# A change to a kernel

A Trainium2 kernel in raw Bass. Each change is traced through the code before it is run; then its result is given, and at the end why.

## The inputs

From the reference program:

~~~python
D_MODEL = 1024
BATCH = 1
SEQ = 256
DEPTH = 2
D_MIX = 2 * D_MODEL
CONV_WIDTH = 4
EPS = 1e-6
N_ADA = 6
SSD_INNER = D_MIX // 2
SSD_HEADDIM = 64
SSD_HEADS = SSD_INNER // SSD_HEADDIM
SSD_GROUPS = 2
SSD_HPG = SSD_HEADS // SSD_GROUPS
SSD_STATE = 128
SSD_CHUNK = 128
SSD_CONV_DIM = SSD_INNER + 2 * SSD_GROUPS * SSD_STATE
HG_WIDTH = D_MIX // 4
HG_EXPAND = 128
HG_HEADS = HG_WIDTH // HG_EXPAND
HG_CHUNK = 64
LRU_WIDTH = D_MIX // 4
LRU_BLOCKS = 8
LRU_BLOCK_W = LRU_WIDTH // LRU_BLOCKS
LRU_C = 8.0
N_EXPERTS = 64
TOP_K = 8
N_EXPERT_GROUPS = 8
E_PER_GROUP = N_EXPERTS // N_EXPERT_GROUPS
TOPK_GROUPS = 4
D_EXPERT = 256
D_SHARED = 256
ROUTED_SCALE = 2.5
MASK_SCORE = -1.0e4
MOE_BLOCK = 256
IN_SIZES = (SSD_INNER, SSD_CONV_DIM, SSD_HEADS, HG_WIDTH, HG_WIDTH, HG_WIDTH, HG_WIDTH, LRU_WIDTH, LRU_WIDTH)
IN_SPLITS = tuple(int(s) for s in np.cumsum(IN_SIZES)[:-1])
D_IN = int(sum(IN_SIZES))
kernel_name = 'hybrid_ssd_hgrn2_rglru_moe_adaln'
~~~

The reference program's inputs, by name, type and shape:

~~~text
x: float32 [1, 256, 1024]
c: float32 [1, 1024]
ada_w: float32 [2, 1024, 6144]
ada_b: float32 [2, 6144]
norm_mix_w: float32 [2, 1024]
norm_ffn_w: float32 [2, 1024]
w_in: float32 [2, 1024, 5648]
ssd_conv_w: float32 [2, 4, 1536]
ssd_conv_b: float32 [2, 1536]
ssd_dt_bias: float32 [2, 16]
ssd_a_log: float32 [2, 16]
ssd_d: float32 [2, 16]
ssd_norm_w: float32 [2, 1024]
hg_lower_bounds: float32 [2, 512]
hg_norm_w: float32 [2, 512]
lru_conv_w: float32 [2, 4, 512]
lru_conv_b: float32 [2, 512]
lru_wa: float32 [2, 8, 64, 64]
lru_ba: float32 [2, 512]
lru_wx: float32 [2, 8, 64, 64]
lru_bx: float32 [2, 512]
lru_lambda: float32 [2, 512]
lru_norm_w: float32 [2, 512]
w_out: float32 [2, 2048, 1024]
router_w: float32 [2, 1024, 64]
router_bias: float32 [2, 64]
exp_gate: float32 [2, 64, 1024, 256]
exp_up: float32 [2, 64, 1024, 256]
exp_down: float32 [2, 64, 256, 1024]
sh_gate: float32 [2, 1024, 256]
sh_up: float32 [2, 1024, 256]
sh_down: float32 [2, 256, 1024]
final_norm_w: float32 [1024]
~~~

## The kernel

This version passes the check below. Parts that the changes do not touch are left out, as marked.

~~~python
import concourse.bass as bass
from concourse import mybir
from contextlib import ExitStack
fp32 = mybir.dt.float32
fp32r = mybir.dt.float32r
uint32 = mybir.dt.uint32
ALU = mybir.AluOpType
ACT = mybir.ActivationFunctionType
AXL = mybir.AxisListType
P = 128
L, T, D = 2, 256, 1024
TT = T // P
KD = D // P
EPS = 1e-6
SSD_IN, SSD_HEADS, SSD_HD, SSD_N = 1024, 16, 64, 128
CH_XBC = (SSD_IN + 4 * SSD_N) // P
HG_H = 4
LRU_J = 4
D_IN = 5648
C_Z, C_XBC, C_DT = 0, SSD_IN, SSD_IN + CH_XBC * P
C_HQ = C_DT + SSD_HEADS
C_HF, C_HV, C_HG, C_LG, C_LX = (C_HQ + 512 * i for i in range(1, 6))
KY = 16
E, DE = 64, 256
SCALE = 2.5
NEG = -1.0e30
RING = 9
W_COLS = ([C_XBC + 256 * i for i in range(6)] + [C_DT] + [C_HF, C_HF + 256, C_HQ, C_HQ + 256]
          + [C_Z + 256 * i for i in range(4)] + [C_LX, C_LX + 256, C_HV, C_HV + 256, C_LG, C_LG + 256,
                                                 C_HG, C_HG + 256])
N_W = len(W_COLS)
U_ADA_MIX = 0
U_W = U_ADA_MIX + 12
U_ADA_FFN = U_W + N_W
U_OUT = U_ADA_FFN + 12
U_MOE = U_OUT + 8 + 2
UNITS = U_MOE + 3 * (E + 1)
PADS = (U_OUT + 8, U_OUT + 9)
assert UNITS % RING == 0
(W_XBC, W_DT, W_HF, W_HQ, W_Z, W_LX, W_HV, W_LG, W_HG) = 0, 6, 7, 9, 11, 15, 17, 19, 21
DVE_UNITS = list(range(W_XBC, W_DT + 1)) + [W_LX, W_LX + 1]
W_BANKS = 3
R_CW, R_CB, R_LCW, R_LCB, R_BA, R_BX, R_LAM, R_LNW, R_HNW, R_SNW, R_LB, R_END = (
    0, 48, 60, 76, 80, 84, 88, 92, 96, 100, 108, 116)
LEVELS = 8
N_PE = U_OUT + 8
N_X = E + 1
X_IT = 3
def slot_of(u):
    return u % RING
def weight_of(u):
    return 0 if u in PADS else 32 if u >= U_MOE and (u - U_MOE) % 3 < 2 else 16
def filled(u):
    return sum(weight_of(q) for q in range(slot_of(u), u + 1, RING))
def per_layer(s):
    return sum(weight_of(q) for q in range(s, UNITS, RING))
def build(nc, a, out):
    ctx = ExitStack()
    with ctx:
        def sem(name):
            return ctx.enter_context(nc.semaphore(name))
        def sb(name, shape, dt=fp32, stack=ctx):
            return stack.enter_context(nc.sbuf_tensor(name, [P] + shape, dt))
        def bcast(ap, axis, n):
            shape = list(ap.shape)
            shape.insert(axis, n)
            return ap.unsqueeze(axis).broadcast_to(shape)
        ring = sb("ring", [RING, 2048])
        x = sb("x", [TT, D])
        ident = sb("ident", [P])
        tri = sb("tri", [P])
        neg = sb("neg", [P])
        ones = sb("ones", [P])
        lt8 = sb("lt8", [64])
        masks = sb("masks", [LEVELS, P], uint32)
        cact = sb("cact", [KD])
        craw = sb("craw", [KD])
        prow = sb("prow", [P])
# ... lines 79 to 82 left out
        gates = sb("gates", [2, D])
# ... lines 84 to 121 left out
        moe = ExitStack()
        xhi = sb("xhi", [KD, T], fp32r, moe)
        xlo = sb("xlo", [KD, T], fp32r, moe)
        h2T = sb("h2T", [KD, T], stack=moe)
        xn2 = sb("xn2", [TT, D], stack=moe)
        whi = [sb(f"whi{i}", [2048], fp32r, moe) for i in range(3)]
        wlo = [sb(f"wlo{i}", [2048], fp32r, moe) for i in range(3)]
        hTh = sb("hTh", [2, T], fp32r, moe)
        hTl = sb("hTl", [2, T], fp32r, moe)
        sg = sb("sg", [TT, DE], stack=moe)
        h = sb("h", [TT, DE], stack=moe)
        rw = sb("rw", [KD, E], stack=moe)
        sc = sb("sc", [TT, E], stack=moe)
        sel = sb("sel", [TT, E], stack=moe)
        rep = sb("rep", [TT, E], stack=moe)
        wts = sb("wts", [TT, E + 1], stack=moe)
        m8 = sb("m8", [TT, 8, 8], stack=moe)
        gsc = sb("gsc", [TT, 8], stack=moe)
        cmp_ = sb("cmp", [2, TT * 64], stack=moe)
        gm = sb("gm", [2, TT, 8], stack=moe)
        t8 = sb("t8", [TT, 8], stack=moe)
        wsum = sb("wsum", [2, TT], stack=moe)
        tmp2 = sb("tmp2", [512], stack=moe)
        moe.close()
        fin = ExitStack()
        fnw = sb("fnw", [D], stack=fin)
        xo = sb("xo", [TT, D], stack=fin)
        fin.close()
        pb = [ctx.enter_context(nc.psum_tensor(f"pb{i}", [P, 512], fp32)) for i in range(8)]
# ... lines 151 to 153 left out
        slots_taken = sem("slots_taken")
        layer_done = sem("layer_done")
        const_in = sem("const_in")
# ... lines 157 to 162 left out
        S = {n: sem(n) for n in SIGNALS}
        def ring_unit(u):
            return ring[:, slot_of(u), :]
        def wait_unit(eng, l, u, it=0):
            eng.wait_ge(full[slot_of(u)], l * per_layer(slot_of(u)) + filled(u) + it * weight_of(u))
        def wait_pe_unit(eng, l, u):
            eng.wait_ge(pe_unit, l * N_PE + u + 1)
        def wait_split(eng, l, j, n):
            eng.wait_ge(x_lo[j], l * N_X + (N_X + 1) + n)
        block = ctx.enter_context(nc.Block())
        @block.sync
        def _(sp):
            ada = a["ada_w"].rearrange("l (p k) (g c) -> l g p k c", p=P, g=6)
# ... lines 176 to 197 left out
            def pair_unit(l, u, src):
                slot_free(l, u)
                sp.dma_start(ring_unit(u).rearrange("p (k c) -> p k c", k=2), src).then_inc(full[slot_of(u)], 16)
            def expert_units(l, n, it, g, up, down):
                u = U_MOE + 3 * n
                for half in range(2):
                    slot_free(l, u + half, it)
                    dst, c = ring_unit(u + half), 1024 * half
                    sp.dma_start(dst[:, 0:1024], g[:, c:c + 1024]).then_inc(full[slot_of(u + half)], 16)
                    sp.dma_start(dst[:, 1024:2048], up[:, c:c + 1024]).then_inc(full[slot_of(u + half)], 16)
                slot_free(l, u + 2, it)
                sp.dma_start(ring_unit(u + 2).rearrange("p (k c) -> p k c", k=2),
                             down).then_inc(full[slot_of(u + 2)], 16)
            def routed(l, n, it=0):
                e = l * E + X_IT * it + (n - 1)
                expert_units(l, n, it, gate_w[e], up_w[e], down_w[e])
            for j in range(3):
                sp.sem_inc(x_lo[j], N_X)
            with sp.Fori(0, L) as l:
                for q in range(12):
# ... lines 218 to 231 left out
                    for n in range(1, X_IT + 1):
                        routed(l, n, it)
                routed(l, E)
            sp.wait_ge(fin_dve, 5)
            sp.dma_start(out.rearrange("b (t p) d -> p (b t) d", p=P), xo[:, :, :]).then_inc(out_sem, 16)
            sp.wait_ge(out_sem, 16)
        @block.scalar
        def _(act):
            A = nc.scalar.activation
            for i, t in enumerate((ident, tri, neg, ones)):
                act.dma_start(t[:, :], a["consts"][:, P * i:P * i + P]).then_inc(const_in, 16)
            act.dma_start(lt8[:, :], a["consts"][:, 4 * P:4 * P + 64]).then_inc(const_in, 16)
            act.dma_start(masks[:, :, :], a["masks"].rearrange("p (l t) -> p l t", l=LEVELS)).then_inc(const_in, 16)
            act.dma_start(craw[:, :], a["c"].rearrange("b (p k) -> (b p) k", p=P)).then_inc(const_in, 16)
            act.dma_start(x[:, :, :], a["x"].rearrange("b (t p) d -> p (b t) d", p=P)).then_inc(const_in, 16)
            act.wait_ge(const_in, 16 * 8)
            A(cact[:, :], craw[:, :], ACT.Silu).then_inc(silu_c, 1)
            def small_params(l):
                rows = [(R_CW, 48, a["ssd_conv_w"][l].rearrange("w (c p) -> (w c) p", p=P)),
                        (R_CB, 12, a["ssd_conv_b"][l].rearrange("(c p) -> c p", p=P)),
                        (R_LCW, 16, a["lru_conv_w"][l].rearrange("w (c p) -> (w c) p", p=P))]
                rows += [(r, n, a[k][l].rearrange("(c p) -> c p", p=P)) for r, n, k in (
                    (R_LCB, 4, "lru_conv_b"), (R_BA, 4, "lru_ba"), (R_BX, 4, "lru_bx"), (R_LAM, 4, "lru_lambda"),
                    (R_LNW, 4, "lru_norm_w"), (R_HNW, 4, "hg_norm_w"), (R_SNW, 8, "ssd_norm_w"))]
                rows.append((R_LB, 4 * L, a["hg_lower_bounds"].rearrange("l (c p) -> (l c) p", p=P)))
                for r, n, src in rows:
                    act.dma_start(prow[r:r + n, :], src).then_inc(S["rows_in"], 16)
                ab = a["ada_b"].rearrange("l (g p k) -> l g p k", g=6, p=P)
                for i, src in enumerate((a["norm_mix_w"][l].rearrange("(p k) -> p k", p=P),
                                         a["norm_ffn_w"][l].rearrange("(p k) -> p k", p=P),
                                         ab[l, 0], ab[l, 1], ab[l, 3], ab[l, 4])):
                    act.dma_start(colp[:, i, :], src).then_inc(S["cols_in"], 16)
                for i in range(2):
                    act.dma_start(gates[:, i, :], a["ada_b"][l, (3 * i + 2) * D:(3 * i + 3) * D]
                                  .partition_broadcast(P)).then_inc(S["cols_in"], 16)
                for i, k in enumerate(("ssd_dt_bias", "ssd_a_log", "ssd_d")):
                    act.dma_start(hb[:, i, :], a[k][l].partition_broadcast(P)).then_inc(S["cols_in"], 16)
                act.dma_start(rbias[:, :], a["router_bias"][l].partition_broadcast(P)).then_inc(S["cols_in"], 16)
                act.wait_ge(S["bd_zero"], 1)
                for i, k in enumerate(("lru_wa", "lru_wx")):
                    w = a[k][l].rearrange("(j b) i o -> b i j o", b=2)
                    for b in range(2):
                        act.dma_start(bd[64 * b:64 * b + 64, i, :, 64 * b:64 * b + 64], w[b]).then_inc(S["bd_in"], 16)
# ... lines 275 to 277 left out
                act.wait_ge(done, TT)
                A(ss[:, 2:4], ss[:, 0:2], ACT.Sqrt, scale=1.0 / D, bias=eps[:, :]).then_inc(root, 1)
            def split_hi(l, j, n, n0, it):
                u = U_MOE + 3 * n0 + j
                wait_unit(act, l, u, it)
                if not (isinstance(n, int) and n == 0):
                    act.wait_ge(S[f"x_used{j}"], n)
                A(whi[j][:, :], ring_unit(u), ACT.Copy).then_inc(S[f"x_hi{j}"], 1)
            def silu_gate(n):
                act.wait_ge(S["x_used1"], n + 1)
                for t in range(TT):
                    A(sg[:, t, :], pb[4 + t][:, 0:DE], ACT.Silu).then_inc(S["silu_g"], 1)
            def hidden_hi(n):
                act.wait_ge(S["h_turned"], n + 1)
                A(hTh[:, :, :], pb[6][:, :].rearrange("p (k t) -> p k t", k=2), ACT.Copy).then_inc(S["h_hi"], 1)
            act.wait_ge(eps_ready, 1)
            with act.Fori(0, L) as l:
# ... lines 295 to 393 left out
                for j in range(4):
                    act.wait_ge(S["h2_ready"], 2 * j + 2)
                    A(xhi[:, 2 * j:2 * j + 2, :], h2T[:, 2 * j:2 * j + 2, :], ACT.Copy).then_inc(S["x_hi"], 1)
                act.wait_ge(S["logits"], 1)
                A(sc[:, :, :], pb[7][:, 0:TT * E], ACT.Sigmoid).then_inc(S["scores"], 1)
                split_hi(l, 0, 0, 0, 0)
                split_hi(l, 1, 0, 0, 0)
                split_hi(l, 0, 1, 1, 0)
                def expert_step(n, n0, it, last=False):
                    silu_gate(n - 1)
                    split_hi(l, 1, n, n0, it)
                    split_hi(l, 2, n - 1, n0 - 1, it)
                    hidden_hi(n - 1)
                    if not last:
                        split_hi(l, 0, n + 1, n0 + 1, it)
                expert_step(1, 1, 0)
                for r in range(1, X_IT):
                    expert_step(1 + r, 1 + r, 0)
                with act.Fori(1, E // X_IT) as it:
                    for r in range(X_IT):
                        expert_step(X_IT * it + 1 + r, 1 + r, it)
                expert_step(E, E, 0, last=True)
                silu_gate(E)
                split_hi(l, 2, E, E, 0)
                hidden_hi(E)
                act.sem_inc(S["end_act"], 1)
                act.wait_ge(layer_done, l + 1)
            act.dma_start(fnw[:, :], a["final_norm_w"].partition_broadcast(P)).then_inc(fin_in, 16)
            for t in range(TT):
# ... lines 423 to 426 left out
        def _(dve):
            V = nc.vector
            order = [0]
            def link(ins):
                order[0] += 1
                ins.then_inc(S["dve_order"], 1)
                dve.wait_ge(S["dve_order"], order[0])
            def own(ins, s, value):
                ins.then_inc(s, 1)
                dve.wait_ge(s, value)
# ... lines 437 to 466 left out
            def split_lo(l, j, n, n0, it):
                dve.wait_ge(S[f"x_hi{j}"], n + 1)
                V.tensor_tensor(wlo[j][:, :], ring_unit(U_MOE + 3 * n0 + j), whi[j][:, :].bitcast(fp32),
                                ALU.subtract).then_inc(x_lo[j], 1)
            def hidden(n):
                dve.wait_ge(S["silu_g"], TT * n + TT)
                for t in range(TT):
                    V.scalar_tensor_tensor(h[:, t, :], sg[:, t, :], wts[:, t, n:n + 1] if isinstance(n, int)
                                           else wts[:, t, bass.ds(n, 1)], pb[4 + t][:, DE:2 * DE],
                                           ALU.mult, ALU.mult).then_inc(S["h_ready"], 1)
            def hidden_lo(n):
                dve.wait_ge(S["h_hi"], n + 1)
                V.tensor_tensor(hTl[:, :, :], pb[6][:, :].rearrange("p (k t) -> p k t", k=2), hTh[:, :, :].bitcast(fp32),
                                ALU.subtract).then_inc(S["h_lo"], 1)
            V.memset(eps[:, :], EPS).then_inc(eps_ready, 1)
            dve.wait_ge(const_in, 16 * 8)
            with dve.Fori(0, L) as l:
                order[0] = 0
                V.memset(bd[:, :, :, :], 0.0).then_inc(S["bd_zero"], 1)
# ... lines 486 to 610 left out
                        V.tensor_tensor_scan(seg, ones[:, :], seg, 0.0, ALU.mult, ALU.add).then_inc(S["dve_order"], 1)
# ... lines 612 to 615 left out
                        V.tensor_copy(buf[i], src).then_inc(S["dve_order"], 1)
# ... lines 617 to 698 left out
                for j in range(4):
                    dve.wait_ge(S["x_hi"], j + 1)
                    V.tensor_tensor(xlo[:, 2 * j:2 * j + 2, :], h2T[:, 2 * j:2 * j + 2, :],
                                    xhi[:, 2 * j:2 * j + 2, :].bitcast(fp32), ALU.subtract).then_inc(S["x_lo"], 1)
                split_lo(l, 0, 0, 0, 0)
                split_lo(l, 1, 0, 0, 0)
                split_lo(l, 0, 1, 1, 0)
                dve.wait_ge(S["scores"], 1)
                link(V.tensor_tensor(sel[:, :, :], sc[:, :, :], bcast(rbias[:, :], 1, TT), ALU.add))
                for t in range(TT):
# ... lines 709 to 726 left out
                for t in range(TT):
                    link(V.max(t8[:, t, :], sel[:, t, :]))
                    link(V.match_replace(rep[:, t, :], in_to_replace=t8[:, t, :], in_values=sel[:, t, :], imm_value=-3.0e4))
                link(V.tensor_tensor(rep[:, :, :], rep[:, :, :], sel[:, :, :], ALU.not_equal))
                link(V.tensor_tensor(rep[:, :, :], rep[:, :, :], sc[:, :, :], ALU.mult))
                link(V.tensor_reduce(wsum[:, 0, :], rep[:, :, :], AXL.X, ALU.add))
                link(V.reciprocal(wsum[:, 1, :], wsum[:, 0, :]))
                for t in range(TT):
                    link(V.tensor_scalar(wts[:, t, 1:E + 1], rep[:, t, :], wsum[:, 1, t:t + 1], SCALE, ALU.mult, ALU.mult))
                link(V.memset(wts[:, :, 0:1], 1.0))
                def expert_step(n, n0, it, last=False):
                    hidden(n - 1)
                    split_lo(l, 1, n, n0, it)
                    split_lo(l, 2, n - 1, n0 - 1, it)
                    hidden_lo(n - 1)
                    if not last:
                        split_lo(l, 0, n + 1, n0 + 1, it)
                for r in range(X_IT):
                    expert_step(1 + r, 1 + r, 0)
                with dve.Fori(1, E // X_IT) as it:
                    for r in range(X_IT):
                        expert_step(X_IT * it + 1 + r, 1 + r, it)
                expert_step(E, E, 0, last=True)
                hidden(E)
                split_lo(l, 2, E, E, 0)
                hidden_lo(E)
                dve.wait_ge(S["gates_f"], 2)
                dve.wait_ge(S["x_used2"], N_X)
                for i in range(4):
                    t, half = divmod(i, 2)
                    cols = slice(512 * half, 512 * half + 512)
                    link(V.tensor_tensor(tmp2[:, :], pb[i][:, :], gates[:, 1, cols], ALU.mult))
                    link(V.tensor_tensor(x[:, t, cols], x[:, t, cols], tmp2[:, :], ALU.add))
                dve.wait_ge(S["end_pe"], 1)
                dve.wait_ge(S["end_act"], 1)
                for s in S.values():
                    dve.sem_clear(s)
                dve.sem_inc(layer_done, 1)
            dve.wait_ge(fin_sq, TT + 1)
# ... lines 766 to 774 left out
        def _(pe):
            M, TR = nc.tensor.matmul, nc.tensor.transpose
# ... lines 777 to 834 left out
                            w = ring_unit(u)[:, 256 * k + P * c:256 * k + P * c + P]
                            ins = M(bank[:, T * c:T * c + T], w, hT[:, k, :], start=k == 0, stop=k == KD - 1)
                ins.then_inc(pe_unit, 1)
            def gate_up(l, n, half):
                wait_split(pe, l, half, n)
                wh, wl = (w[half][:, :].rearrange("p (g k c) -> p g k c", g=2, k=4) for w in (whi, wlo))
                for k in range(4):
                    for t in range(TT):
                        xs = slice(P * t, P * t + P)
                        kk = 4 * half + k
                        first, last = half == 0 and k == 0, half == 1 and k == 3
                        bank = pb[4 + t][:, :]
                        M(bank, xhi[:, kk, xs], wh[:, :, k, :], start=first, stop=False)
                        M(bank, xhi[:, kk, xs], wl[:, :, k, :], start=False, stop=False)
                        ins = M(bank, xlo[:, kk, xs], wh[:, :, k, :], start=False, stop=last)
                ins.then_inc(S[f"x_used{half}"], 1)
            def turn_hidden(n):
                pe.wait_ge(S["h_ready"], TT * n + TT)
                for hc in range(2):
                    for t in range(TT):
                        ins = TR(pb[6][:, T * hc + P * t:T * hc + P * t + P], h[:, t, P * hc:P * hc + P], ident[:, :])
                ins.then_inc(S["h_turned"], 1)
            def down(l, n, first=False, last=False):
                wait_split(pe, l, 2, n)
                pe.wait_ge(S["h_lo"], n + 1)
                wh, wl = (w[2][:, :].rearrange("p (k c) -> p k c", k=2) for w in (whi, wlo))
                for hc in range(2):
                    for t in range(TT):
                        for half in range(2):
                            ts, cs = slice(P * t, P * t + P), slice(512 * half, 512 * half + 512)
                            acc = pb[2 * t + half][:, :]
                            M(acc, hTh[:, hc, ts], wh[:, hc, cs], start=first and hc == 0, stop=False)
                            M(acc, hTh[:, hc, ts], wl[:, hc, cs], start=False, stop=False)
                            ins = M(acc, hTl[:, hc, ts], wh[:, hc, cs], start=False, stop=last and hc == 1)
                ins.then_inc(S["x_used2"], 1)
            pe.wait_ge(const_in, 16 * 8)
            pe.wait_ge(silu_c, 1)
            with pe.Fori(0, L) as l:
                pe.wait_ge(S["rows_in"], 16 * 11)
                TR(pb[1][:, 0:R_END], prow[0:R_END, :], ident[0:R_END, 0:R_END]).then_inc(S["params_turned"], 1)
                pe.wait_ge(S["cols_in"], 16 * 12)
                ada(l, U_ADA_MIX, pb[0], (pb[2], pb[3]))
# ... lines 877 to 1040 left out
                        ins = M(pb[7][:, E * t:E * t + E], h2T[:, k, chunk(t)], rw[:, k, :], start=k == 0, stop=k == KD - 1)
                ins.then_inc(S["logits"], 1)
                pe.wait_ge(S["x_lo"], 4)
                gate_up(l, 0, 0)
                gate_up(l, 0, 1)
                def expert_step(n, first=False):
                    pe.wait_ge(S["h_ready"], TT * n)
                    gate_up(l, n, 0)
                    turn_hidden(n - 1)
                    gate_up(l, n, 1)
                    down(l, n - 1, first=first)
                for n in range(1, X_IT + 1):
                    expert_step(n, first=n == 1)
                with pe.Fori(1, E // X_IT) as it:
                    for r in range(X_IT):
                        expert_step(X_IT * it + 1 + r)
                expert_step(E)
                turn_hidden(E)
                down(l, E, last=True)
                pe.sem_inc(S["end_pe"], 1)
                pe.wait_ge(layer_done, l + 1)
SIGNALS = """rows_in cols_in bd_zero bd_in params_turned pcol modc_s modc ss_mix root_mix xn_ready h_chunks hT_ready
    gates_m gates_f lb_in lb_exp lam_in lam_exp lam_ln lruc_ready conv xbc_ready conv_lx w_act
    dt_in dt_exp dt_ln a_ready acum_done dec_in dec eacum k_ready cb_done cb_ready btok_done btok_ready
    xs_turned xh_ready xdt_ready xdec_ready st_done st_ready diff_done diff_sub diff_exp m_ready ydiag yoff
    y_taken yoff_taken y_gated y_sq y_root y_norm y_turned yT_ready logf lev_in lev_exp lev_ready att_done att_taken
    cross_done cross_ready o_done o_sq o_sum o_root gate_mm gate_sig lru_tanh lru_exp lru_w lru_sqrt lru_y lru_sq
    lru_sum lru_root x_mid router_in ss_ffn root_ffn xn2_ready h2_chunks h2_ready x_hi x_lo logits scores
    x_hi0 x_hi1 x_hi2 x_used0 x_used1 x_used2 silu_g h_ready h_turned h_hi h_lo dve_order end_pe end_act""".split()
def kernel(**inputs):
    import numpy as np
    import concourse.bacc as bacc
    from concourse.bass_utils import run_bass_kernel_spmd
    i = np.arange(P)
    part, col = i[:, None], i[None, :]
    consts = np.concatenate([
        (part == col).astype(np.float32),
        (part <= col).astype(np.float32),
        np.where(col < part, np.float32(NEG), np.float32(0)),
        np.ones((P, P), np.float32),
        np.broadcast_to((np.arange(8)[None, :] < np.arange(8)[:, None]).astype(np.float32).reshape(1, 64), (P, 64)),
    ], axis=1)
    masks = [part == col]
    for level in range(1, LEVELS):
        m = 1 << (level - 1)
# ... lines 1086 to 1091 left out
    aps = {k[3:]: nc.dram_tensor(k, v.shape, mybir.dt.from_np(v.dtype), kind="ExternalInput").ap()
           for k, v in arrays.items()}
    out = nc.dram_tensor("out", (1, T, D), fp32, kind="ExternalOutput").ap()
# ... lines 1095 to 1098 left out
~~~

## The check

Each version is built for the chip and then run in the instruction-level simulator with its race detector on. The run must end, and the outputs must be finite and agree with the reference within bounds. A version can fail by a data race, a semaphore race, a deadlock, NaN or inf, wrong values, a read of memory that it has not written, or a refusal by the build. The simulator fills memory that was never written with NaN and refuses most reads of bytes that still belong to an earlier tile. The race detector takes semaphore waits and drains, with what follows from them, as order. Queue order serves between TensorE's matmuls and transposes, except in the row-tile case below; on another engine it does not order a compute instruction's write after an earlier compute instruction's read, whatever the distance. It also counts as data races, when nothing orders them, two engines on one PSUM bank and 32-partition quadrant, reads included; two matmuls from different row tiles of one tiling mode into one bank and quadrant; and two Pool instructions in which different Q7 cores both read or both write the same 16 partitions, the cores being counted from each operand's start partition. A wait on an engine's compute instruction covers its earlier compute instructions. Most reads of SBUF or PSUM bytes last written under another tensor's name are refused, padding included.

## Change 1, to the kernel above

~~~diff
--- before.py
+++ after.py
@@ -45,6 +45,7 @@
 LEVELS = 8
 N_PE = U_OUT + 8
 N_X = E + 1
+SLOTS = P
 X_IT = 3
 def slot_of(u):
     return u % RING
@@ -72,6 +73,7 @@
         neg = sb("neg", [P])
         ones = sb("ones", [P])
         lt8 = sb("lt8", [64])
+        iota = sb("iota", [SLOTS])
         masks = sb("masks", [LEVELS, P], uint32)
         cact = sb("cact", [KD])
         craw = sb("craw", [KD])
@@ -123,7 +125,9 @@
         xhi = sb("xhi", [KD, T], fp32r, moe)
         xlo = sb("xlo", [KD, T], fp32r, moe)
         h2T = sb("h2T", [KD, T], stack=moe)
-        xn2 = sb("xn2", [TT, D], stack=moe)
+        before = ExitStack()
+        xn2 = sb("xn2", [TT, D], stack=before)
+        before.close()
         whi = [sb(f"whi{i}", [2048], fp32r, moe) for i in range(3)]
         wlo = [sb(f"wlo{i}", [2048], fp32r, moe) for i in range(3)]
         hTh = sb("hTh", [2, T], fp32r, moe)
@@ -134,7 +138,19 @@
         sc = sb("sc", [TT, E], stack=moe)
         sel = sb("sel", [TT, E], stack=moe)
         rep = sb("rep", [TT, E], stack=moe)
-        wts = sb("wts", [TT, E + 1], stack=moe)
+        chosen = sb("chosen", [TT, E], stack=moe)
+        wts = sb("wts", [TT, E + 2], stack=moe)
+        place = sb("place", [TT, E + 2], stack=moe)
+        place2 = sb("place2", [TT, E + 2], stack=moe)
+        counts = sb("counts", [E + 2], stack=moe)
+        over = sb("over", [1], uint32, moe)
+        xth = sb("xth", [TT, D], fp32r, moe)
+        xtl = sb("xtl", [TT, D], fp32r, moe)
+        pick = sb("pick", [TT, SLOTS], fp32r, moe)
+        put = sb("put", [T], fp32r, moe)
+        hhi = sb("hhi", [DE], fp32r, moe)
+        hlo = sb("hlo", [DE], fp32r, moe)
+        wslot = sb("wslot", [1], stack=moe)
         m8 = sb("m8", [TT, 8, 8], stack=moe)
         gsc = sb("gsc", [TT, 8], stack=moe)
         cmp_ = sb("cmp", [2, TT * 64], stack=moe)
@@ -142,6 +158,7 @@
         t8 = sb("t8", [TT, 8], stack=moe)
         wsum = sb("wsum", [2, TT], stack=moe)
         tmp2 = sb("tmp2", [512], stack=moe)
+        xeh, xel = xhi[:, :, 0:SLOTS], xlo[:, :, 0:SLOTS]
         moe.close()
         fin = ExitStack()
         fnw = sb("fnw", [D], stack=fin)
@@ -169,6 +186,12 @@
             eng.wait_ge(pe_unit, l * N_PE + u + 1)
         def wait_split(eng, l, j, n):
             eng.wait_ge(x_lo[j], l * N_X + (N_X + 1) + n)
+        def overflow_pass(eng, l, expert):
+            eng.wait_ge(S["over"], 1)
+            flag = eng.value_load(over[0:1, 0:1], min_val=0, max_val=1)
+            with eng.If(flag > 0):
+                with eng.Fori(0, E) as e:
+                    expert(l, e)
         block = ctx.enter_context(nc.Block())
         @block.sync
         def _(sp):
@@ -211,6 +234,15 @@
             def routed(l, n, it=0):
                 e = l * E + X_IT * it + (n - 1)
                 expert_units(l, n, it, gate_w[e], up_w[e], down_w[e])
+            def overflow_loads(l, e):
+                sp.wait_ge(S["over_x"], 4 * e + 4)
+                sp.sem_inc(slots_taken, 1)
+                ex = l * E + e
+                for half in range(2):
+                    c = 1024 * half
+                    sp.dma_start(ring[:, half, 0:1024], gate_w[ex][:, c:c + 1024]).then_inc(S["over_full"], 16)
+                    sp.dma_start(ring[:, half, 1024:2048], up_w[ex][:, c:c + 1024]).then_inc(S["over_full"], 16)
+                sp.dma_start(ring[:, 2, :].rearrange("p (k c) -> p k c", k=2), down_w[ex]).then_inc(S["over_full"], 16)
             for j in range(3):
                 sp.sem_inc(x_lo[j], N_X)
             with sp.Fori(0, L) as l:
@@ -232,6 +264,7 @@
                     for n in range(1, X_IT + 1):
                         routed(l, n, it)
                 routed(l, E)
+                overflow_pass(sp, l, overflow_loads)
             sp.wait_ge(fin_dve, 5)
             sp.dma_start(out.rearrange("b (t p) d -> p (b t) d", p=P), xo[:, :, :]).then_inc(out_sem, 16)
             sp.wait_ge(out_sem, 16)
@@ -241,10 +274,11 @@
             for i, t in enumerate((ident, tri, neg, ones)):
                 act.dma_start(t[:, :], a["consts"][:, P * i:P * i + P]).then_inc(const_in, 16)
             act.dma_start(lt8[:, :], a["consts"][:, 4 * P:4 * P + 64]).then_inc(const_in, 16)
+            act.dma_start(iota[:, :], a["consts"][:, 4 * P + 64:5 * P + 64]).then_inc(const_in, 16)
             act.dma_start(masks[:, :, :], a["masks"].rearrange("p (l t) -> p l t", l=LEVELS)).then_inc(const_in, 16)
             act.dma_start(craw[:, :], a["c"].rearrange("b (p k) -> (b p) k", p=P)).then_inc(const_in, 16)
             act.dma_start(x[:, :, :], a["x"].rearrange("b (t p) d -> p (b t) d", p=P)).then_inc(const_in, 16)
-            act.wait_ge(const_in, 16 * 8)
+            act.wait_ge(const_in, 16 * 9)
             A(cact[:, :], craw[:, :], ACT.Silu).then_inc(silu_c, 1)
             def small_params(l):
                 rows = [(R_CW, 48, a["ssd_conv_w"][l].rearrange("w (c p) -> (w c) p", p=P)),
@@ -278,17 +312,28 @@
                 act.wait_ge(done, TT)
                 A(ss[:, 2:4], ss[:, 0:2], ACT.Sqrt, scale=1.0 / D, bias=eps[:, :]).then_inc(root, 1)
             def split_hi(l, j, n, n0, it):
-                u = U_MOE + 3 * n0 + j
-                wait_unit(act, l, u, it)
+                wait_unit(act, l, U_MOE + 3 * n0 + j, it)
                 if not (isinstance(n, int) and n == 0):
                     act.wait_ge(S[f"x_used{j}"], n)
-                A(whi[j][:, :], ring_unit(u), ACT.Copy).then_inc(S[f"x_hi{j}"], 1)
-            def silu_gate(n):
+                A(whi[j][:, :], ring_unit(U_MOE + 3 * n0 + j), ACT.Copy).then_inc(S[f"x_hi{j}"], 1)
+            def silu_gate(n, tiles=1):
                 act.wait_ge(S["x_used1"], n + 1)
-                for t in range(TT):
+                for t in range(tiles):
                     A(sg[:, t, :], pb[4 + t][:, 0:DE], ACT.Silu).then_inc(S["silu_g"], 1)
+            def tokens_hi(n, half):
+                act.wait_ge(S["gathered"], 2 * (n - 1) + half + 1)
+                A(xeh[:, 4 * half:4 * half + 4, :], pb[5][:, :].rearrange("p (k s) -> p k s", k=4),
+                  ACT.Copy).then_inc(S["xe_hi"], 1)
+            def put_copy(n):
+                act.wait_ge(S["pick_turned"], n)
+                if not isinstance(n, int) or n > 1:
+                    act.wait_ge(S["h_spread"], n)
+                A(put[:, :], pb[7][:, 0:T], ACT.Copy).then_inc(S["put_ready"], 1)
+            def row_hi(n):
+                act.wait_ge(S["h_ready"], TT + n)
+                A(hhi[:, :], h[:, 0, :], ACT.Copy).then_inc(S["row_hi"], 1)
             def hidden_hi(n):
-                act.wait_ge(S["h_turned"], n + 1)
+                act.wait_ge(S["h_spread"], n + 1)
                 A(hTh[:, :, :], pb[6][:, :].rearrange("p (k t) -> p k t", k=2), ACT.Copy).then_inc(S["h_hi"], 1)
             act.wait_ge(eps_ready, 1)
             with act.Fori(0, L) as l:
@@ -396,26 +441,48 @@
                     A(xhi[:, 2 * j:2 * j + 2, :], h2T[:, 2 * j:2 * j + 2, :], ACT.Copy).then_inc(S["x_hi"], 1)
                 act.wait_ge(S["logits"], 1)
                 A(sc[:, :, :], pb[7][:, 0:TT * E], ACT.Sigmoid).then_inc(S["scores"], 1)
+                for j in range(4):
+                    act.wait_ge(S["rows_turned"], j + 1)
+                    A(xth[:, j // 2, 512 * (j % 2):512 * (j % 2) + 512], pb[j][:, :], ACT.Copy).then_inc(S["xt_hi"], 1)
                 split_hi(l, 0, 0, 0, 0)
                 split_hi(l, 1, 0, 0, 0)
                 split_hi(l, 0, 1, 1, 0)
+                silu_gate(0, TT)
+                tokens_hi(1, 0)
+                tokens_hi(1, 1)
+                split_hi(l, 1, 1, 1, 0)
                 def expert_step(n, n0, it, last=False):
-                    silu_gate(n - 1)
-                    split_hi(l, 1, n, n0, it)
                     split_hi(l, 2, n - 1, n0 - 1, it)
                     hidden_hi(n - 1)
                     if not last:
+                        tokens_hi(n + 1, 0)
+                    put_copy(n)
+                    if not last:
                         split_hi(l, 0, n + 1, n0 + 1, it)
-                expert_step(1, 1, 0)
-                for r in range(1, X_IT):
+                    silu_gate(n)
+                    if not last:
+                        tokens_hi(n + 1, 1)
+                    row_hi(n)
+                    if not last:
+                        split_hi(l, 1, n + 1, n0 + 1, it)
+                for r in range(X_IT):
                     expert_step(1 + r, 1 + r, 0)
                 with act.Fori(1, E // X_IT) as it:
                     for r in range(X_IT):
                         expert_step(X_IT * it + 1 + r, 1 + r, it)
                 expert_step(E, E, 0, last=True)
-                silu_gate(E)
                 split_hi(l, 2, E, E, 0)
                 hidden_hi(E)
+                def overflow(l, e):
+                    act.wait_ge(S["over_pe"], 5 * e + 2)
+                    for half in range(2):
+                        A(h2T[:, 4 * half:4 * half + 4, 0:SLOTS], pb[(5, 7)[half]][:, :].rearrange("p (k s) -> p k s", k=4),
+                          ACT.Copy).then_inc(S["over_act"], 1)
+                    act.wait_ge(S["over_pe"], 5 * e + 3)
+                    A(put[:, :], pb[6][:, 0:T], ACT.Copy).then_inc(S["over_act"], 1)
+                    act.wait_ge(S["over_pe"], 5 * e + 4)
+                    A(sg[:, 0, :], pb[4][:, 0:DE], ACT.Silu).then_inc(S["over_act"], 1)
+                overflow_pass(act, l, overflow)
                 act.sem_inc(S["end_act"], 1)
                 act.wait_ge(layer_done, l + 1)
             act.dma_start(fnw[:, :], a["final_norm_w"].partition_broadcast(P)).then_inc(fin_in, 16)
@@ -469,17 +536,35 @@
                 V.tensor_tensor(wlo[j][:, :], ring_unit(U_MOE + 3 * n0 + j), whi[j][:, :].bitcast(fp32),
                                 ALU.subtract).then_inc(x_lo[j], 1)
             def hidden(n):
-                dve.wait_ge(S["silu_g"], TT * n + TT)
+                dve.wait_ge(S["silu_g"], n + TT)
+                dve.wait_ge(S["wslot"], n)
+                V.scalar_tensor_tensor(h[:, 0, :], sg[:, 0, :], wslot[:, 0:1], pb[4][:, DE:2 * DE],
+                                       ALU.mult, ALU.mult).then_inc(S["h_ready"], 1)
+            def row_lo(n):
+                dve.wait_ge(S["row_hi"], n)
+                dve.wait_ge(S["h_ready"], TT + n)
+                V.tensor_tensor(hlo[:, :], h[:, 0, :], hhi[:, :].bitcast(fp32), ALU.subtract).then_inc(S["row_lo"], 1)
+            def tokens_lo(n, half):
+                dve.wait_ge(S["xe_hi"], 2 * (n - 1) + half + 1)
+                V.tensor_tensor(xel[:, 4 * half:4 * half + 4, :], pb[5][:, :].rearrange("p (k s) -> p k s", k=4),
+                                xeh[:, 4 * half:4 * half + 4, :].bitcast(fp32), ALU.subtract).then_inc(S["xe_lo"], 1)
+            def column(tile, t, n):
+                return tile[:, t, n:n + 1] if isinstance(n, int) else tile[:, t, bass.ds(n, 1)]
+            def make_pick(n):
+                if not isinstance(n, int) or n > 1:
+                    dve.wait_ge(S["pick_turned"], n - 1)
                 for t in range(TT):
-                    V.scalar_tensor_tensor(h[:, t, :], sg[:, t, :], wts[:, t, n:n + 1] if isinstance(n, int)
-                                           else wts[:, t, bass.ds(n, 1)], pb[4 + t][:, DE:2 * DE],
-                                           ALU.mult, ALU.mult).then_inc(S["h_ready"], 1)
+                    V.tensor_scalar(pick[:, t, :], iota[:, :], column(place, t, n), None, ALU.is_equal).then_inc(S["pick"], 1)
+            def slot_weights(n):
+                dve.wait_ge(S["pick_turned"], n)
+                dve.wait_ge(S["h_ready"], TT + n - 1)
+                V.tensor_copy(wslot[:, :], pb[7][:, T:T + 1]).then_inc(S["wslot"], 1)
             def hidden_lo(n):
                 dve.wait_ge(S["h_hi"], n + 1)
                 V.tensor_tensor(hTl[:, :, :], pb[6][:, :].rearrange("p (k t) -> p k t", k=2), hTh[:, :, :].bitcast(fp32),
                                 ALU.subtract).then_inc(S["h_lo"], 1)
             V.memset(eps[:, :], EPS).then_inc(eps_ready, 1)
-            dve.wait_ge(const_in, 16 * 8)
+            dve.wait_ge(const_in, 16 * 9)
             with dve.Fori(0, L) as l:
                 order[0] = 0
                 V.memset(bd[:, :, :, :], 0.0).then_inc(S["bd_zero"], 1)
@@ -700,9 +785,12 @@
                     dve.wait_ge(S["x_hi"], j + 1)
                     V.tensor_tensor(xlo[:, 2 * j:2 * j + 2, :], h2T[:, 2 * j:2 * j + 2, :],
                                     xhi[:, 2 * j:2 * j + 2, :].bitcast(fp32), ALU.subtract).then_inc(S["x_lo"], 1)
+                for j in range(4):
+                    dve.wait_ge(S["xt_hi"], j + 1)
+                    part = (slice(None), j // 2, slice(512 * (j % 2), 512 * (j % 2) + 512))
+                    V.tensor_tensor(xtl[part], pb[j][:, :], xth[part].bitcast(fp32), ALU.subtract).then_inc(S["xt_lo"], 1)
                 split_lo(l, 0, 0, 0, 0)
                 split_lo(l, 1, 0, 0, 0)
-                split_lo(l, 0, 1, 1, 0)
                 dve.wait_ge(S["scores"], 1)
                 link(V.tensor_tensor(sel[:, :, :], sc[:, :, :], bcast(rbias[:, :], 1, TT), ALU.add))
                 for t in range(TT):
@@ -727,27 +815,53 @@
                 for t in range(TT):
                     link(V.max(t8[:, t, :], sel[:, t, :]))
                     link(V.match_replace(rep[:, t, :], in_to_replace=t8[:, t, :], in_values=sel[:, t, :], imm_value=-3.0e4))
-                link(V.tensor_tensor(rep[:, :, :], rep[:, :, :], sel[:, :, :], ALU.not_equal))
-                link(V.tensor_tensor(rep[:, :, :], rep[:, :, :], sc[:, :, :], ALU.mult))
+                own(V.tensor_tensor(chosen[:, :, :], rep[:, :, :], sel[:, :, :], ALU.not_equal), S["chosen"], 1)
+                link(V.tensor_tensor(rep[:, :, :], chosen[:, :, :], sc[:, :, :], ALU.mult))
                 link(V.tensor_reduce(wsum[:, 0, :], rep[:, :, :], AXL.X, ALU.add))
                 link(V.reciprocal(wsum[:, 1, :], wsum[:, 0, :]))
                 for t in range(TT):
-                    link(V.tensor_scalar(wts[:, t, 1:E + 1], rep[:, t, :], wsum[:, 1, t:t + 1], SCALE, ALU.mult, ALU.mult))
-                link(V.memset(wts[:, :, 0:1], 1.0))
+                    V.tensor_scalar(wts[:, t, 1:E + 1], rep[:, t, :], wsum[:, 1, t:t + 1], SCALE, ALU.mult,
+                                    ALU.mult).then_inc(S["wts"], 1)
+                dve.wait_ge(S["placed"], 1)
+                link(V.memset(place[:, :, :], -1.0))
+                link(V.tensor_tensor(place[:, :, 1:E + 1], pb[7][:, 0:TT * E].rearrange("p (t e) -> p t e", t=TT),
+                                     chosen[:, :, :], ALU.mult))
+                link(V.tensor_scalar(place[:, :, 1:E + 1], place[:, :, 1:E + 1], -1.0, None, ALU.add))
+                link(V.tensor_scalar(place2[:, :, :], place[:, :, :], float(-SLOTS), None, ALU.add))
+                link(V.tensor_copy(counts[:, 0:E], pb[7][:, TT * E:(TT + 1) * E]))
+                link(V.tensor_reduce(counts[:, E:E + 1], counts[:, 0:E], AXL.X, ALU.max))
+                link(V.tensor_scalar(counts[:, E + 1:E + 2], counts[:, E:E + 1], SLOTS + 0.5, None, ALU.is_gt))
+                own(V.tensor_copy(over[:, :], counts[:, E + 1:E + 2]), S["over"], 1)
+                make_pick(1)
+                split_lo(l, 0, 1, 1, 0)
+                dve.wait_ge(S["silu_g"], TT)
+                for t in range(TT):
+                    V.tensor_tensor(h[:, t, :], sg[:, t, :], pb[4 + t][:, DE:2 * DE], ALU.mult).then_inc(S["h_ready"], 1)
+                tokens_lo(1, 0)
+                tokens_lo(1, 1)
+                slot_weights(1)
+                make_pick(2)
+                split_lo(l, 1, 1, 1, 0)
                 def expert_step(n, n0, it, last=False):
-                    hidden(n - 1)
-                    split_lo(l, 1, n, n0, it)
                     split_lo(l, 2, n - 1, n0 - 1, it)
                     hidden_lo(n - 1)
                     if not last:
+                        tokens_lo(n + 1, 0)
                         split_lo(l, 0, n + 1, n0 + 1, it)
+                    hidden(n)
+                    if not last:
+                        tokens_lo(n + 1, 1)
+                        slot_weights(n + 1)
+                        make_pick(n + 2)
+                    row_lo(n)
+                    if not last:
+                        split_lo(l, 1, n + 1, n0 + 1, it)
                 for r in range(X_IT):
                     expert_step(1 + r, 1 + r, 0)
                 with dve.Fori(1, E // X_IT) as it:
                     for r in range(X_IT):
                         expert_step(X_IT * it + 1 + r, 1 + r, it)
                 expert_step(E, E, 0, last=True)
-                hidden(E)
                 split_lo(l, 2, E, E, 0)
                 hidden_lo(E)
                 dve.wait_ge(S["gates_f"], 2)
@@ -757,6 +871,28 @@
                     cols = slice(512 * half, 512 * half + 512)
                     link(V.tensor_tensor(tmp2[:, :], pb[i][:, :], gates[:, 1, cols], ALU.mult))
                     link(V.tensor_tensor(x[:, t, cols], x[:, t, cols], tmp2[:, :], ALU.add))
+                def overflow(l, e):
+                    for t in range(TT):
+                        V.tensor_scalar(pick[:, t, :], iota[:, :], place2[:, t, bass.ds(e + 1, 1)], None,
+                                        ALU.is_equal).then_inc(S["over_pick"], 1)
+                    dve.wait_ge(S["over_pe"], 5 * e + 3)
+                    V.tensor_copy(wslot[:, :], pb[6][:, T:T + 1]).then_inc(S["over_dve"], 1)
+                    dve.wait_ge(S["over_act"], 4 * e + 4)
+                    dve.wait_ge(S["over_dve"], 3 * e + 1)
+                    V.scalar_tensor_tensor(h[:, 0, :], sg[:, 0, :], wslot[:, 0:1], pb[4][:, DE:2 * DE], ALU.mult,
+                                           ALU.mult).then_inc(S["over_dve"], 1)
+                    dve.wait_ge(S["over_pe"], 5 * e + 5)
+                    V.tensor_copy(xn2[:, 0, 0:512], pb[6][:, :]).then_inc(S["over_dve"], 1)
+                    dve.wait_ge(S["over_down"], e + 1)
+                    for i in range(4):
+                        t, half = divmod(i, 2)
+                        cols = slice(512 * half, 512 * half + 512)
+                        V.tensor_tensor(xn2[:, 1, cols], pb[i][:, :], gates[:, 1, cols], ALU.mult).then_inc(S["over_prod"], 1)
+                        dve.wait_ge(S["over_prod"], 4 * e + i + 1)
+                        V.tensor_tensor(x[:, t, cols], x[:, t, cols], xn2[:, 1, cols], ALU.add).then_inc(S["over_x"], 1)
+                        dve.wait_ge(S["over_x"], 4 * e + 4 + i + 1)
+                dve.sem_inc(S["over_x"], 4)
+                overflow_pass(dve, l, overflow)
                 dve.wait_ge(S["end_pe"], 1)
                 dve.wait_ge(S["end_act"], 1)
                 for s in S.values():
@@ -835,11 +971,11 @@
                             w = ring_unit(u)[:, 256 * k + P * c:256 * k + P * c + P]
                             ins = M(bank[:, T * c:T * c + T], w, hT[:, k, :], start=k == 0, stop=k == KD - 1)
                 ins.then_inc(pe_unit, 1)
-            def gate_up(l, n, half):
+            def gate_up(l, n, half, tiles=1):
                 wait_split(pe, l, half, n)
                 wh, wl = (w[half][:, :].rearrange("p (g k c) -> p g k c", g=2, k=4) for w in (whi, wlo))
                 for k in range(4):
-                    for t in range(TT):
+                    for t in range(tiles):
                         xs = slice(P * t, P * t + P)
                         kk = 4 * half + k
                         first, last = half == 0 and k == 0, half == 1 and k == 3
@@ -848,12 +984,44 @@
                         M(bank, xhi[:, kk, xs], wl[:, :, k, :], start=False, stop=False)
                         ins = M(bank, xlo[:, kk, xs], wh[:, :, k, :], start=False, stop=last)
                 ins.then_inc(S[f"x_used{half}"], 1)
-            def turn_hidden(n):
-                pe.wait_ge(S["h_ready"], TT * n + TT)
+            def gather_half(bank, half):
+                for k in range(4):
+                    for t in range(TT):
+                        for part in (xth, xtl):
+                            ins = M(bank[:, P * k:P * k + P], part[:, t, P * (4 * half + k):P * (4 * half + k) + P], pick[:, t, :],
+                                    start=t == 0 and part is xth, stop=t == TT - 1 and part is xtl)
+                return ins
+            def gather(n, half):
+                pe.wait_ge(S["pick"], TT * n)
+                if half or not isinstance(n, int) or n > 1:
+                    pe.wait_ge(S["xe_lo"], 2 * (n - 1) + half)
+                gather_half(pb[5], half).then_inc(S["gathered"], 1)
+            def turn_pick(bank, wcol):
+                for t in range(TT):
+                    TR(bank[:, P * t:P * t + P], pick[:, t, :].bitcast(fp32), ident[:, :])
+                for t in range(TT):
+                    ins = M(bank[:, T:T + 1], pick[:, t, :].bitcast(fp32), wcol(t), start=t == 0, stop=t == TT - 1)
+                return ins
+            def turned(n):
+                if not isinstance(n, int) or n > 1:
+                    pe.wait_ge(S["put_ready"], n - 1)
+                    pe.wait_ge(S["wslot"], n - 1)
+                turn_pick(pb[7], lambda t: wts[:, t, n:n + 1] if isinstance(n, int)
+                          else wts[:, t, bass.ds(n, 1)]).then_inc(S["pick_turned"], 1)
+            def turn_hidden():
+                pe.wait_ge(S["h_ready"], TT)
                 for hc in range(2):
                     for t in range(TT):
                         ins = TR(pb[6][:, T * hc + P * t:T * hc + P * t + P], h[:, t, P * hc:P * hc + P], ident[:, :])
-                ins.then_inc(S["h_turned"], 1)
+                ins.then_inc(S["h_spread"], 1)
+            def spread(n):
+                pe.wait_ge(S["row_lo"], n)
+                pe.wait_ge(S["put_ready"], n)
+                for hc in range(2):
+                    for part in (hhi, hlo):
+                        ins = M(pb[6][:, T * hc:T * hc + T], part[:, P * hc:P * hc + P], put[:, :],
+                                start=part is hhi, stop=part is hlo)
+                ins.then_inc(S["h_spread"], 1)
             def down(l, n, first=False, last=False):
                 wait_split(pe, l, 2, n)
                 pe.wait_ge(S["h_lo"], n + 1)
@@ -867,7 +1035,7 @@
                             M(acc, hTh[:, hc, ts], wl[:, hc, cs], start=False, stop=False)
                             ins = M(acc, hTl[:, hc, ts], wh[:, hc, cs], start=False, stop=last and hc == 1)
                 ins.then_inc(S["x_used2"], 1)
-            pe.wait_ge(const_in, 16 * 8)
+            pe.wait_ge(const_in, 16 * 9)
             pe.wait_ge(silu_c, 1)
             with pe.Fori(0, L) as l:
                 pe.wait_ge(S["rows_in"], 16 * 11)
@@ -1041,22 +1209,76 @@
                         ins = M(pb[7][:, E * t:E * t + E], h2T[:, k, chunk(t)], rw[:, k, :], start=k == 0, stop=k == KD - 1)
                 ins.then_inc(S["logits"], 1)
                 pe.wait_ge(S["x_lo"], 4)
-                gate_up(l, 0, 0)
-                gate_up(l, 0, 1)
-                def expert_step(n, first=False):
-                    pe.wait_ge(S["h_ready"], TT * n)
+                for t in range(TT):
+                    for half in range(2):
+                        for k in range(4):
+                            ins = TR(pb[2 * t + half][:, P * k:P * k + P], h2T[:, 4 * half + k, chunk(t)], ident[:, :])
+                        ins.then_inc(S["rows_turned"], 1)
+                gate_up(l, 0, 0, TT)
+                gate_up(l, 0, 1, TT)
+                pe.wait_ge(S["chosen"], 1)
+                M(pb[7][:, 0:E], tri[:, :], chosen[:, 0, :], start=True, stop=True)
+                M(pb[7][:, E:2 * E], tri[:, :], chosen[:, 1, :], start=True, stop=False)
+                M(pb[7][:, E:2 * E], ones[:, :], chosen[:, 0, :], start=False, stop=True)
+                M(pb[7][:, 2 * E:3 * E], ones[:, :], chosen[:, 0, :], start=True, stop=False)
+                M(pb[7][:, 2 * E:3 * E], ones[:, :], chosen[:, 1, :], start=False, stop=True).then_inc(S["placed"], 1)
+                pe.wait_ge(S["wts"], TT)
+                pe.wait_ge(S["over"], 1)
+                pe.wait_ge(S["h_ready"], TT)
+                pe.wait_ge(S["xt_lo"], 4)
+                gather(1, 0)
+                gather(1, 1)
+                turned(1)
+                def expert_step(n, first=False, last=False):
+                    if not (isinstance(n, int) and n == 1):
+                        pe.wait_ge(S["h_ready"], TT + n - 1)
                     gate_up(l, n, 0)
-                    turn_hidden(n - 1)
+                    if first:
+                        turn_hidden()
+                    else:
+                        spread(n - 1)
+                    if not last:
+                        gather(n + 1, 0)
                     gate_up(l, n, 1)
+                    if not last:
+                        gather(n + 1, 1)
+                        turned(n + 1)
                     down(l, n - 1, first=first)
                 for n in range(1, X_IT + 1):
                     expert_step(n, first=n == 1)
                 with pe.Fori(1, E // X_IT) as it:
                     for r in range(X_IT):
                         expert_step(X_IT * it + 1 + r)
-                expert_step(E)
-                turn_hidden(E)
+                expert_step(E, last=True)
+                spread(E)
                 down(l, E, last=True)
+                def overflow(l, e):
+                    pe.wait_ge(S["over_pick"], TT * e + TT)
+                    pe.wait_ge(S["over_x"], 4 * e + 4)
+                    for half in range(2):
+                        gather_half(pb[(5, 7)[half]], half).then_inc(S["over_pe"], 1)
+                    turn_pick(pb[6], lambda t: wts[:, t, bass.ds(e + 1, 1)]).then_inc(S["over_pe"], 1)
+                    pe.wait_ge(S["over_act"], 4 * e + 2)
+                    pe.wait_ge(S["over_full"], 16 * (5 * e + 5))
+                    for k in range(KD):
+                        w = ring[:, k // 4, :].rearrange("p (g k c) -> p g k c", g=2, k=4)
+                        ins = M(pb[4][:, :], h2T[:, k, 0:SLOTS], w[:, :, k % 4, :], start=k == 0, stop=k == KD - 1)
+                    ins.then_inc(S["over_pe"], 1)
+                    pe.wait_ge(S["over_act"], 4 * e + 3)
+                    pe.wait_ge(S["over_dve"], 3 * e + 2)
+                    for hc in range(2):
+                        ins = M(pb[6][:, T * hc:T * hc + T], h[:, 0, P * hc:P * hc + P], put[:, :].bitcast(fp32),
+                                start=True, stop=True)
+                    ins.then_inc(S["over_pe"], 1)
+                    pe.wait_ge(S["over_dve"], 3 * e + 3)
+                    for t in range(TT):
+                        for half in range(2):
+                            for hc in range(2):
+                                ins = M(pb[2 * t + half][:, :], xn2[:, 0, T * hc + P * t:T * hc + P * t + P],
+                                        ring[:, 2, 1024 * hc + 512 * half:1024 * hc + 512 * half + 512],
+                                        start=hc == 0, stop=hc == 1)
+                    ins.then_inc(S["over_down"], 1)
+                overflow_pass(pe, l, overflow)
                 pe.sem_inc(S["end_pe"], 1)
                 pe.wait_ge(layer_done, l + 1)
 SIGNALS = """rows_in cols_in bd_zero bd_in params_turned pcol modc_s modc ss_mix root_mix xn_ready h_chunks hT_ready
@@ -1066,7 +1288,9 @@
     y_taken yoff_taken y_gated y_sq y_root y_norm y_turned yT_ready logf lev_in lev_exp lev_ready att_done att_taken
     cross_done cross_ready o_done o_sq o_sum o_root gate_mm gate_sig lru_tanh lru_exp lru_w lru_sqrt lru_y lru_sq
     lru_sum lru_root x_mid router_in ss_ffn root_ffn xn2_ready h2_chunks h2_ready x_hi x_lo logits scores
-    x_hi0 x_hi1 x_hi2 x_used0 x_used1 x_used2 silu_g h_ready h_turned h_hi h_lo dve_order end_pe end_act""".split()
+    x_hi0 x_hi1 x_hi2 x_used0 x_used1 x_used2 silu_g h_ready h_spread h_hi h_lo
+    rows_turned xt_hi xt_lo chosen placed wts over pick pick_turned put_ready wslot gathered xe_hi xe_lo row_hi row_lo
+    over_x over_full over_pe over_act over_dve over_pick over_down over_prod dve_order end_pe end_act""".split()
 def kernel(**inputs):
     import numpy as np
     import concourse.bacc as bacc
@@ -1079,6 +1303,7 @@
         np.where(col < part, np.float32(NEG), np.float32(0)),
         np.ones((P, P), np.float32),
         np.broadcast_to((np.arange(8)[None, :] < np.arange(8)[:, None]).astype(np.float32).reshape(1, 64), (P, 64)),
+        np.broadcast_to(i[None, :].astype(np.float32), (P, P)),
     ], axis=1)
     masks = [part == col]
     for level in range(1, LEVELS):
~~~

### Trace

1. The hunks in order.
 - Constants: `SLOTS = P` and an `iota` tile, 512 bytes.
 - Tiles: `xn2` moves to a stack closed before `whi`. New are `chosen`, `place`, `place2`, `counts`, `over`, `xth`, `xtl`, `pick`, `put`, `hhi`, `hlo`, `wslot`, and the views `xeh` and `xel`.
 - `overflow_pass`: waits `S["over"]`, loads a flag, runs a conditional loop.
 - SP: `overflow_loads`, and `overflow_pass` at the end of a layer.
 - ACT: ninth constant DMA, `tokens_hi`, `put_copy`, `row_hi`, reordered steps, overflow body.
 - DVE: `make_pick`, `slot_weights`, `tokens_lo`, `row_lo`, placement, overflow body.
 - PE: row transposes into pb0-3, gather to pb5, turned pick to pb7, spread to pb6, overflow body.
 - `SIGNALS` grows and `h_turned` becomes `h_spread`; `consts` gains 128 columns.

2. Constants. The width becomes 4*128 + 64 + 128 = 704, and the `iota` slice is 576:704. Nine DMAs give 144, and ACT, DVE and PE all wait 16 * 9. Agrees.

3. Space. The moe stack in bytes: 24576 (`xhi`, `xlo`, `h2T`) + 49152 (`whi`, `wlo`) + 10240 (`hTh`, `hTl`, `sg`, `h`, `rw`) + 2048 (`sc`, `sel`, `rep`, `chosen`) + 1584 + 268 + 16384 + 4096 + 4 + 3856 = 112208. The printed permanent tiles (ring 73728, x, gates, masks and the small ones) come to 97600. The sum is 209808, against roughly 208 KiB = 212992 usable by the Trainium skill's SBUF page. The other tiles are in left-out lines, so the total cannot be formed; no finding. `SIGNALS` counts 129 names, and with the few others they stay below the 256 on the core, of which some are reserved.

4. Does `whi0` over `xn2` break a read? Both hold 8192 bytes. `split_hi(l, 0, 0, 0, 0)` follows the `h2_ready` waits, when the normalised rows have been turned. In the overflow body every `xn2` part is written under that name before it is read. Closed by those lines.

5. pb5, first trips. `gate_up(l, 0, 1, TT)` fills pb4 and pb5. PE waits `h_ready` 2 before `gather(1, 0)`, so both readers are finished. `gather(1, 1)` waits `xe_lo` 1, and `gather(2, 0)` waits 2. ACT's copy precedes DVE's subtraction through `xe_hi`. At n = 64 no gather waits for `xe_lo` 128 before `gate_up(64, 1)`; is `xel` half 1 unordered? Step 63 of DVE runs `tokens_lo(64, 1)` and then `split_lo(l, 1, 64, ...)`, and PE's `wait_split` on that covers the earlier instruction. Closed.

6. pb7: `put_copy(n)` on ACT and `slot_weights(n)` on DVE both read it after `pick_turned` n. Can they meet, reads included? For n = 1, `put_copy(1)` follows `tokens_hi(2, 0)`, which needs `gather(2, 0)`, which needs `pick` 4 from `make_pick(2)`, issued after `slot_weights(1)`. For n = 10, `put_copy(10)` follows `hidden_hi(9)`, which needs `spread(9)`, which needs `row_lo` 9, issued after `slot_weights(10)` in DVE's step 9. For n = 64 the same chain goes through `row_lo` 63. PE's `turned` waits both `put_ready` and `wslot`. Ordered throughout.

7. pb6, `h` and `put`. `spread(n)` waits `row_lo` n, which DVE issues after `hidden_lo(n - 1)`, so pb6 is free. `put_copy(n)` waits `h_spread` n, which is `spread(n - 1)`. `hidden(n)` overwrites `h` after `silu_g` n + 2, which follows `gate_up(n, 1)` and so `spread(n - 1)` and its `row_lo`. `hTh` is rewritten only after `spread(n)`, which PE queues behind `down(n - 1)`. These hold.

8. Indices and progress. `Fori(1, 21)` runs it 1..20, so n = 4..63, then 64. `make_pick(65)` at n = 63 reads `place` column 65 of 66, set to -1 by the memset. `wts` columns 0 and 65 stay unwritten, but `turned` uses only 1..64. PE's step n needs `x_lo`, `row_lo(n - 1)` and `pick` n + 1, all issued in DVE's step n - 1 or earlier. No cycle appears.

9. pb0-3: the row transposes are read by ACT, then by DVE, and PE waits `xt_lo` 4 before `down(l, 0, first=True)`. The earlier users of these banks are in left-out lines; no verdict from that.

10. `S["over"]`. DVE raises it once per layer: `own(V.tensor_copy(over[:, :], ...), S["over"], 1)`. Waiters are SP, ACT, DVE and PE through `eng.wait_ge(S["over"], 1)`. It is a member of `S`, so at layer end DVE runs `for s in S.values(): dve.sem_clear(s)`. What orders the clear after each wait? PE's wait precedes `pe.sem_inc(S["end_pe"], 1)` and ACT's precedes `act.sem_inc(S["end_act"], 1)`; DVE waits for both. DVE's own wait is in program order.

11. SP's wait sits after `routed(l, E)`. Does anything SP does after it reach DVE before the clear? Take a layer with no count over 128, the expected case for 256 tokens with 8 choices among 64 experts. The flag is 0 and the conditional body, with `over_full` and `slots_taken`, is skipped. SP then goes on to the next layer's loads or to `sp.wait_ge(fin_dve, 5)`. The last SP effects that layer l consumes are expert 64's DMAs, issued before the wait. They let PE finish `down(l, E, last=True)`, raise `end_pe`, and let DVE clear. No `end_sp` exists, and the printed lines between `overflow_pass(dve, l, overflow)` and the clear wait only on `end_pe` and `end_act`.

12. Does the long time from issue to clear count as order? The Trainium skill's architecture page states that engines run independently and synchronise only through semaphores. SP stalled just before its wait would find `over` at 0: in layer 0 it would wait for a later raise that itself needs SP's next loads. Elapsed time therefore does not close this; the clear is unordered with SP's wait.

13. In an overflowing layer, `over_full` reaches PE and closes the path, since SP's loads follow its waits. That needs a count above 128 in every layer, which the router's spread makes unlikely. SP's `value_load` of `over` comes after the wait; whether next-layer writers of overlaid bytes are ordered behind it rests on left-out lines.

14. Weighing. The PSUM chains of steps 5 to 7, the indices and the loop counts close. The fault that remains is on every schedule of a layer without overflow: DVE clears `S["over"]` with nothing tying it to SP's wait. The possible byte race on `over` and the unformed space total rank below it. The forecast is a semaphore race at the end of the first layer.

Verdict before the run: it fails with a semaphore race (chance of passing: 13 in 100).

### Result

The version failed with a semaphore race.

~~~text
SemaphoreRace: DVE (I-2455) clears semaphore 230:over from 1 to 0 and is not ordered after SP (I-760)'s wait for it >= 1, which this update can make false again: on hardware the wait may pass before that, after it, or never.
~~~

## Trying a fix

Steps 10 to 12 found it: the message's semaphore 230:over is `S["over"]`, SP (I-760) waits for 1 in `overflow_pass`, and DVE (I-2455) clears it from 1 to 0. DVE needs a signal raised by SP after that pass; `end_act` with count 2 supplies it.

~~~diff
--- before.py
+++ after.py
@@ -266,4 +266,5 @@
                 routed(l, E)
                 overflow_pass(sp, l, overflow_loads)
+                sp.sem_inc(S["end_act"], 1)
             sp.wait_ge(fin_dve, 5)
             sp.dma_start(out.rearrange("b (t p) d -> p (b t) d", p=P), xo[:, :, :]).then_inc(out_sem, 16)
@@ -895,5 +896,5 @@
                 overflow_pass(dve, l, overflow)
                 dve.wait_ge(S["end_pe"], 1)
-                dve.wait_ge(S["end_act"], 1)
+                dve.wait_ge(S["end_act"], 2)
                 for s in S.values():
                     dve.sem_clear(s)
~~~

ACT and SP each raise `end_act` once a layer, so 2 means both have left `overflow_pass`, SP's flag load included. The clears then follow SP's wait, and no semaphore number is added. SP needs nothing of that layer's end, so no cycle appears. The next raise by SP likely follows layer_done through the left-out `slot_free`. A later fault that the first one hid, in layer 1 or the left-out lines, remains possible but weighs less. Chance of passing: 81 in 100.

The patched version passed the check.

The run confirms that `end_act` at 2 orders the clear after SP's pass in the simulator, with no second fault; the patched version was not run on a chip. The patch cures the fault: it keeps the whole change and makes DVE's layer end wait for SP to leave the pass. That SP's next raise follows `layer_done` rests on the left-out `slot_free`, as the forecast said with "likely". Nothing printed shows that the overflow bodies ran, so the pass is not shown to cover their own waits.

## Why change 1 failed

The deciding rule comes from the message and the code: a clear must be ordered after every wait that it can make false. Before the change no printed SP line waited on a member of `S`, so `end_pe` and `end_act` were enough for the waits shown.

A chip could be harmed (not run). The Trainium skill's architecture page says engines synchronise only through semaphores. An SP that reached its wait late in layer 0 would find 0, and the next raise, in layer 1, needs SP's own loads. Expert 64's transfers and matmuls lie between SP's last loads and the clear, so a hang there is possible rather than usual.

The trace in hindsight. Steps 10 and 11 decided it, and they hold.

One claim of step 8 needs correcting: "`x_lo`, `row_lo(n - 1)` and `pick` n + 1, all issued in DVE's step n - 1 or earlier". `down(l, n - 1)` waits on `x_lo[2]` from `split_lo(l, 2, n - 1, ...)`, and on `h_lo` from `hidden_lo(n - 1)`. Both open DVE's step n. `gather(n + 1, 1)` likewise waits on `tokens_lo(n + 1, 0)` of step n.

Steps 4 and 9 and the total in step 3 touch left-out lines. Step 13's router spread is a guess. The build of the passing version settles the doubt on space, and its run settles the one on deadlock for the simulator only. The possible second fault, the byte race left open at step 13's `value_load` (the overlaid bytes are in left-out lines), is absent from the patched version, where SP's increment follows that load.

To carry over. When a change gives an engine a new wait on a semaphore that another engine clears each round, check that something this engine does after the wait reaches the clearing engine on every branch, the skipped body included.
